# A change to a kernel

A Trainium2 kernel in raw Bass. Each change is traced through the code before it is run; then its result is given, and at the end why.

## The inputs

From the reference program:

~~~python
D_MODEL = 1024
BATCH = 1
SEQ = 1024
DEPTH = 1
DEC_BATCH = 1
DEC_SEQ = 256
PAST_LEN = 128
D_MIX = D_MODEL
HEAD_DIM = 64
D_ATTN = D_MIX // 2
N_HEADS = D_ATTN // HEAD_DIM
N_KV_HEADS = 2
Q_PER_KV = N_HEADS // N_KV_HEADS
D_KV = N_KV_HEADS * HEAD_DIM
D_CONV = D_MIX - D_ATTN
CONV_WIDTH = 31
CONV_PAD = CONV_WIDTH // 2
D_IN = D_ATTN + 2 * D_KV + 2 * D_CONV
N_EXPERTS = 16
CAPACITY_FACTOR = 2
D_EXPERT = D_MODEL
GRID_W = 64
ROPE_THETA = 10000.0
ROPE_AXIS_DIM = HEAD_DIM // 2
Q_BLOCK = 128
EPS = 1e-6
kernel_name = "hybrid_conformer_axialgqa_ec_moe_encoder"
_drawn_inputs = setup_inputs
def setup_inputs(seed: int = 0) -> dict:
    key = jax.random.key(seed)
    ks = jax.random.split(key, 24)
    f32 = jnp.float32
    nrm = lambda k, shape, sc: jax.random.normal(k, shape, f32) * sc
    D = D_MODEL
    return {
        "x_prompt": nrm(ks[0], (BATCH, SEQ, D), 1.0),
        "x_sample": nrm(ks[1], (DEC_BATCH, DEC_SEQ, D), 1.0),
        "c_prompt": nrm(ks[2], (BATCH, D), 1.0),
        "c_sample": nrm(ks[3], (DEC_BATCH, D), 1.0),
        "ada_w": nrm(ks[4], (DEPTH, D, 6 * D), 0.5 * D ** -0.5),
        "ada_b": nrm(ks[5], (DEPTH, 6 * D), 0.02),
        "norm_mix": 1.0 + nrm(ks[6], (DEPTH, D), 0.05),
        "w_in": nrm(ks[7], (DEPTH, D, D_IN), D ** -0.5),
        "q_norm": 1.0 + nrm(ks[8], (DEPTH, HEAD_DIM), 0.05),
        "k_norm": 1.0 + nrm(ks[9], (DEPTH, HEAD_DIM), 0.05),
        "conv_w": nrm(ks[10], (DEPTH, CONV_WIDTH, 1, D_CONV), CONV_WIDTH ** -0.5),
        "conv_b": nrm(ks[11], (DEPTH, D_CONV), 0.02),
        "conv_ln_g": 1.0 + nrm(ks[12], (DEPTH, D_CONV), 0.05),
        "conv_ln_b": nrm(ks[13], (DEPTH, D_CONV), 0.02),
        "w_out": nrm(ks[14], (DEPTH, D_MIX, D), D_MIX ** -0.5),
        "norm_ffn": 1.0 + nrm(ks[15], (DEPTH, D), 0.05),
        "w_router": nrm(ks[16], (DEPTH, D, N_EXPERTS), D ** -0.5),
        "w_gate": nrm(ks[17], (DEPTH, N_EXPERTS, D, D_EXPERT), D ** -0.5),
        "w_up": nrm(ks[18], (DEPTH, N_EXPERTS, D, D_EXPERT), D ** -0.5),
        "w_down": nrm(ks[19], (DEPTH, N_EXPERTS, D_EXPERT, D), D_EXPERT ** -0.5),
    }
def setup_inputs(seed=0):
    import zlib
    import numpy as np
    out = dict(_drawn_inputs(seed))
    spreads = {}
    factors = {'ada_b': 3.94,
     'norm_mix': 6.786,
     'q_norm': 8.0,
     'k_norm': 8.0,
     'conv_b': 8.0,
     'conv_ln_g': 7.046,
     'conv_ln_b': 8.0,
     'norm_ffn': 5.212}
    for name, (base, spread) in spreads.items():
        noise = np.random.default_rng([zlib.crc32(name.encode()), seed]).standard_normal(out[name].shape)
        drawn = base * np.exp(spread * noise) if base else spread * noise
        out[name] = __import__('jax').numpy.asarray(drawn.astype(out[name].dtype))
    for name, factor in factors.items():
        out[name] = (out[name] * factor).astype(out[name].dtype)
    return out
~~~

## The kernel

This version passes the check below. Parts that the changes do not touch are left out, as marked.

~~~python
from contextlib import ExitStack
import numpy as np
import concourse.bass as bass
from concourse import mybir
F32 = mybir.dt.float32
F32R = mybir.dt.float32r
U32 = mybir.dt.uint32
ACT = mybir.ActivationFunctionType
ALU = mybir.AluOpType
AX = mybir.AxisListType
P = 128
D = 1024
KC = D // P
SP_TOK, SS_TOK = 1024, 256
TOK = SP_TOK + SS_TOK
NT = TOK // P
NPAIR = NT // 2
HD = 64
NH = 8
NKV = 2
QPK = NH // NKV
DA = NH * HD
DKV = NKV * HD
DC = D - DA
CC = DC // P
TAPS = 31
# ... lines 27 to 42 left out
PROMPT_TILES = SP_TOK // P
SHIFT1, SCALE1, GATE1, SHIFT2, SCALE2, GATE2 = (i * KC for i in range(6))
ADA_BLOCK = 512
STRIP = 32
ADA_SETS = ((SHIFT1, 4), (GATE1, 4), (SCALE2, 4))
ROW_C, ROW_NMIX, ROW_NFFN, ROW_CB, ROW_LG, ROW_LB, ROW_AB = 0, 16, 24, 32, 36, 40, 44
ROWS = ROW_AB + 48
def encoder_layer(nc, x_p, x_s, c_p, c_s, ada_w, ada_b, norm_mix, w_in, q_norm, k_norm, conv_w, conv_b,
# ... lines 51 to 56 left out
    Z1 = small + 16384
    Z2 = Z1 + 81920
    Z3 = Z2 + 93184
    at = {"small": small}
    def put(name, shape, dt, offset):
        return nc.alloc_sbuf_tensor_at(name, shape, dt, offset=offset)
# ... lines 63 to 68 left out
    ident = keep("ident", [P, P])
# ... lines 70 to 82 left out
    negmax = keep("negmax", [P, 4])
# ... lines 84 to 103 left out
    taps_row = put("taps_row", [TAPS, DC], F32, Z3 + 512)
    gains = put("gains", [P, 2, HD], F32, Z3 + 2560)
    ngains = put("ngains", [P, 2, HD], F32, Z3 + 3072)
    cos_sb = put("cos_sb", [P, 8, HD // 2], F32, Z3 + 4096)
    sin_sb = put("sin_sb", [P, 8, HD // 2], F32, Z3 + 5120)
# ... lines 109 to 115 stand in the diff
    sq = put("sq", [P, 10, HD], F32, Z3 + 15360)
    rot1 = sq
    rot2 = put("rot2", [P, 10, HD], F32, Z3 + 17920)
    sig = put("sig", [P, 2, 2 * P], F32, Z2 + 4096 * (SP_TOK // P - 2))
    ada2_at = [Z1, Z1 + 8192] + [Z1 + 32768 + 8192 * i for i in range(KC - 2)]
    ada2 = [put(f"ada2_{k}", [P, 4 * ADA_BLOCK], F32, ada2_at[k]) for k in range(KC)]
    c_at = (Z3, Z3 + 4096, Z3 + 10240)
    c_t = [put(f"c_t{i}", [P, CC, n], F32, c_at[i]) for i, (_, n) in enumerate(SPANS)]
    w_out_sb = put("w_out_sb", [P, KC, D], F32, Z1)
# ... lines 125 to 133 stand in the diff
    x_again = put("x_again", [P, 2, D], F32, Z1 + 32768)
    x1 = put("x1", [P, 2, D], F32, Z1 + 40960)
    xn2 = put("xn2", [P, 2, D], F32, Z1 + 49152)
    h2_t = put("h2_t", [P, KC, 2 * P], F32, Z2 + 65536)
    w_hi = put("w_hi", [P, KC, D], F32R, Z2)
# ... lines 139 to 161 left out
    STREAM = NPH * KC
    RING = STREAM // 2
# ... lines 164 to 173 left out
    gate2_p = put("gate2_p", [P, D], F32, Z3 + 16384)
# ... lines 175 to 183 left out
    gate2_s = put("gate2_s", [P, D // 4], F32, at["small"])
    bias_rows = put("bias_rows", [8, D // 4], F32, at["small"] + 8192)
    assert at["small"] + 8192 + D <= Z1
    with ExitStack() as ctx:
        two = [ctx.enter_context(nc.psum_tensor(f"banks{2 * i}", [P, 2, 512], F32)) for i in range(4)]
        def bank(k):
            return two[k // 2][:, k % 2, :]
        def sem(name):
            return ctx.enter_context(nc.semaphore(name))
# ... lines 193 to 201 left out
        fills_made = sem("fills_made")
# ... lines 203 to 207 left out
        rows_ready = sem("rows_ready")
# ... lines 209 to 219 left out
        t_free = [sem(f"t_free{i}") for i in range(2)]
# ... lines 221 to 233 left out
        high_ready = sem("high_ready")
        bias_rows_loaded = sem("bias_rows_loaded")
# ... lines 236 to 242 stand in the diff
        turned = sem("turned")
# ... lines 244 to 252 stand in the diff
        var_ready = sem("var_ready")
        root_ready = sem("root_ready")
# ... lines 255 to 263 left out
        mix_gated = sem("mix_gated")
# ... lines 265 to 306 left out
        chunk_used = sem("chunk_used")
# ... lines 308 to 321 left out
        gate2_made = sem("gate2_made")
        gate2_ready = sem("gate2_ready")
        strip_no_made = sem("strip_no_made")
        pe_steps = sem("pe_steps")
        act_steps = sem("act_steps")
        pool_steps = sem("pool_steps")
        turn_at = {}
        n_turns = [0]
# ... lines 330 to 343 left out
        def pair(p):
            return (p + NPAIR - 1) % NPAIR
        def tile(q):
            return 2 * pair(q // 2) + q % 2
# ... lines 348 to 352 left out
        def attention_phases():
            n = 0
            for t0, nt in ((0, SP_TOK // P), (SP_TOK // P, SS_TOK // P)):
                for j in range(NKV):
                    yield j, t0, nt, n
                    n += nt
# ... lines 359 to 376 stand in the diff
            o = P * (q - (PROMPT_TILES, 0, FIRST // P)[s])
            return t_mix[:, :, P * q:P * (q + 1)], t_c[s][:, :, o:o + P]
        block = ctx.enter_context(nc.Block())
        @block.sync
        def _(sp):
            for r, src, n in ((ROW_C, c_p[0], KC), (ROW_C + KC, c_s[0], KC), (ROW_NMIX, norm_mix[0], KC),
                              (ROW_NFFN, norm_ffn[0], KC), (ROW_CB, conv_b[0], CC), (ROW_LG, ln_g[0], CC),
                              (ROW_LB, ln_b[0], CC), (ROW_AB, ada_b[0], 6 * KC)):
                sp.dma_start(rows[r:r + n, :], src.rearrange("(k q) -> k q", q=P)).then_inc(rows_loaded, 16)
            sp.dma_start(taps_row[:, :], conv_w[0, :, 0, :]).then_inc(rows_loaded, 16)
# ... lines 387 to 427 left out
            def load_gate_up(e, h, before=None):
                for i in range(KC // 2):
                    if before is not None:
                        sp.wait_ge(chunk_used, before + KC * h + 2 * i + 2)
                    pair = slice(2 * i, 2 * i + 2)
                    sp.dma_start(raw[h][:, pair, 0:D // 2], gate_view[e, h, :, pair, :]).then_inc(raw_loaded[2 * h + i // 2], 16)
                    sp.dma_start(raw[h][:, pair, D // 2:D], up_view[e, h, :, pair, :]).then_inc(raw_loaded[2 * h + i // 2], 16)
            def load_down(e, before=None):
                for i in range(KC // 2):
                    if before is not None:
                        sp.wait_ge(chunk_used, before + 2 * KC + 2 * i + 2)
                    pair = slice(2 * i, 2 * i + 2)
                    sp.dma_start(raw[2][:, pair, :], down_view[e, :, pair, :]).then_inc(raw_loaded[4 + i // 2], 16)
# ... lines 441 to 447 stand in the diff
                if p == NPAIR - 1:
                    sp.wait_ge(mix_ready, NT)
                    load_gate_up(0, 0)
                for a in range(2):
# ... lines 452 to 454 left out
                    sp.wait_ge(x1_ready, q + 1)
                    sp.dma_start(dst_y[P * a:P * (a + 1), :], x1[:, a, :]).then_inc(y_stored[a], 16)
                    sp.wait_ge(xn2_ready, q + 1)
                    sp.dma_start(dst_n[P * a:P * (a + 1), :], xn2[:, a, :]).then_inc(xn_stored[a], 16)
# ... lines 459 to 466 left out
        def _(pool):
# ... lines 468 to 474 left out
            pool.memset(a_t[:, :, 0:A_PROMPT], 0.0).then_inc(fills_made, 1)
            pool.memset(a_t[:, :, A_PROMPT + SP_TOK:A_SAMPLE], 0.0).then_inc(fills_made, 1)
            pool.memset(a_t[:, :, A_SAMPLE + SS_TOK:A_ROW], 0.0).then_inc(fills_made, 1)
            pool.wait_ge(fills_made, 5)
            for j in range(4):
                if j:
                    pool.wait_ge(strip_no_made, j)
                pool.memset(strip_no[STRIP * j:STRIP * (j + 1), :], float(j)).then_inc(strip_no_made, 1)
            pool.wait_ge(strip_no_made, 4)
            pool.memset(flip[:, :], 0.0).then_inc(flip_made, 1)
# ... lines 485 to 491 stand in the diff
                if q:
                    pool.wait_ge(rotated, q)
                pool.tensor_tensor(sq[:, :, :], qk[a][:, :, :], qk[a][:, :, :], ALU.mult).then_inc(sq_ready, 1)
# ... lines 495 to 498 left out
                for b in range(2):
                    for g, h0, nh in ((0, 0, NH), (1, NH, NKV)):
# ... lines 501 to 528 stand in the diff
            for q in range(NT):
                p, a = q // 2, q % 2
                pool.wait_ge(x_reloaded, 16 * (p + 1))
                pool.wait_ge(mix_gated, q + 1)
                pool.tensor_tensor(x1[:, a, :], x1[:, a, :], x_again[:, a, :], ALU.add).then_inc(x1_ready, 1)
            def fetch(e, n):
                pool.tensor_copy(i_now[:, 0:1], i_top_p[:, bass.ds(e, 1)]).then_inc(idx_copied, 1)
                pool.tensor_copy(i_now[0:CAP_S, 1:2], i_top_s[0:CAP_S, bass.ds(e, 1)]).then_inc(idx_copied, 1)
                pool.wait_ge(idx_copied, n)
                pool.sem_inc(pool_steps, 1)
# ... lines 539 to 545 stand in the diff
            pool.sem_inc(ye_free, 1)
            fetch(0, 2)
            y_s_strips = y_s[0].rearrange("t (j c) -> (t j) c", j=4)
            def expert(e, more):
# ... lines 550 to 553 left out
                pool.tensor_copy(i_now[:, 2:3], i_top_p[:, bass.ds(e, 1)]).then_inc(idx_copied, 1)
                pool.tensor_copy(i_now[:, 3:4], i_row_s[:, bass.ds(e, 1)]).then_inc(idx_copied, 1)
# ... lines 556 to 570 left out
        def _(act):
# ... lines 572 to 592 left out
            def x_out(p, i):
                n = turn_at["x", p] + i
                act.wait_ge(t_ready[n % 2], n // 2 + 1)
                for c in range(2):
                    k = 2 * i + c
                    last = act.activation(h_t[:, (p + 1) % 2, k, :], bank(n % 2)[:, 256 * c:256 * (c + 1)], ACT.Identity,
                                          scale=a1[:, k, group(pair(p)):group(pair(p)) + 1],
                                          bias=mod[:, SHIFT1 + k, group(pair(p)):group(pair(p)) + 1])
# ... lines 601 to 613 left out
            def copies(p, a):
# ... lines 615 to 618 left out
                act.wait_ge(qkv_ready, 2 * q + 1)
# ... lines 620 to 626 stand in the diff
            def sigmoid(p, i):
                n = CC * p + i
                act.wait_ge(u_ready, n + 1)
# ... lines 630 to 636 stand in the diff
            x_out(0, 2)
# ... lines 638 to 662 left out
            def squares(s):
                for c in range(CC):
                    act.wait_ge(centred, CC * s + c + 1)
                    act.activation(sq_c[s][:, c, :], c_t[s][:, c, :], ACT.Square).then_inc(squared, 1)
# ... lines 667 to 671 left out
            def silu_span(s):
                for c in range(CC):
                    act.wait_ge(scaled, CC * s + c + 1)
                    act.activation(c_t[s][:, c, :], c_t[s][:, c, :], ACT.Silu, scale=cols[:, ROW_LG + c:ROW_LG + c + 1],
                                   bias=cols[:, ROW_LB + c:ROW_LB + c + 1]).then_inc(conv_out, 1)
            def gate_row_out(n):
                act.wait_ge(gate_rows_ready, n + 1)
                act.activation(gate1_row[:, n // 2, 512 * (n % 2):512 * (n % 2) + 512], bank(4 + n % 2), ACT.Copy).then_inc(gate_rows_copied, 1)
# ... lines 680 to 686 left out
            copy_rows(2)
# ... lines 688 to 751 stand in the diff
                a = q % 2
# ... lines 753 to 758 left out
                act.activation(xn2[:, a, :], x1[:, a, :], ACT.Square, accum_out=ss_x[:, 0:1]).then_inc(x1_squared, 1)
                act.wait_ge(x1_squared, q + 1)
                act.activation(rt_x[:, 0:1], ss_x[:, 0:1], ACT.Sqrt, scale=1.0 / D, bias=eps_col[:, :]).then_inc(x1_root, 1)
            def h2_out(p):
                if p:
                    act.wait_ge(logits_ready, p)
                for i in range(0, 4, 2):
                    n = 4 * p + i
                    act.wait_ge(t2_ready[n % 2], n // 2 + 1)
                    for c in range(2):
                        k = 2 * i + c
                        last = act.activation(h2_t[:, k, :], bank(4 + n % 2)[:, 256 * c:256 * (c + 1)], ACT.Identity,
                                              scale=a2[:, k, group(p):group(p) + 1],
                                              bias=mod[:, SHIFT2 + k, group(p):group(p) + 1])
# ... lines 773 to 787 left out
                act.activation(v, v, ACT.Exp).then_inc(router_exp, 1)
# ... lines 789 to 797 stand in the diff
            def split_high(e, c):
                ph, k = c // KC, c % KC
                act.wait_ge(raw_loaded[c // 4], (32 if ph == 2 else 64) * (e + 1))
                act.wait_ge(chunk_used, STREAM * e + c + 1)
                act.activation(high[c % RING][:, :], raw[ph][:, k, :], ACT.Copy).then_inc(hi_ready, 1)
# ... lines 803 to 805 left out
            def silu_rows(e, h):
                act.wait_ge(chunk_used, RING + STREAM * e + KC * (h + 1))
# ... lines 808 to 820 left out
            def x_high(e, h):
                act.wait_ge(x_scaled, 2 * e + h + 1)
                act.activation(x_hi[:, 4 * h:4 * h + 4, :], x_full[:, 4 * h:4 * h + 4, :], ACT.Copy).then_inc(x_hi_ready, 1)
            act.wait_ge(mix_ready, NT)
            for c in range(5):
                split_high(0, c)
            for a in range(2):
                act.wait_ge(xn_stored[a], 16 * NPAIR)
# ... lines 829 to 834 stand in the diff
            x_high(0, 1)
# ... lines 836 to 869 left out
        def _(pe):
# ... lines 871 to 987 left out
            def mod_row(out, row, bias_row, c, n):
                m = out.shape[0]
                pe.matmul(out, ident[:, row:row + 1].to_broadcast([P, m]), mod_rows[:, c:c + n], start=True, stop=False)
                for i in range(n // 256):
                    last = pe.matmul(out[:, 256 * i:256 * (i + 1)], ident[0:8, bias_row + i:bias_row + i + 1].to_broadcast([8, m]),
                                     bias_rows[:, :], start=False, stop=(i == n // 256 - 1))
                return last
# ... lines 995 to 1020 left out
            for n in (last_turn - 1, last_turn):
# ... lines 1022 to 1036 stand in the diff
                pe.wait_ge(probs_ready, n + 1)
                kk = nk // 2
                for half in range(2):
                    pe.wait_ge(turn_bank_free, 2 * n + half + 1)
                    for k in range(kk):
# ... lines 1042 to 1099 stand in the diff
                    pe.wait_ge(mix_gated, q - 1)
                attn, conv = tile_parts(mix_lo, c_lo, q)
# ... lines 1102 to 1121 left out
            def route(p):
# ... lines 1123 to 1126 left out
                for k in range(KC):
                    last = pe.matmul(bank(6)[0:NE, 0:2 * P], router[:, k, :], h2_t[:, k, :], start=(k == 0), stop=(k == KC - 1))
# ... lines 1129 to 1135 stand in the diff
                project_out(2 * p, 1)
                if p:
# ... lines 1138 to 1154 left out
            for i in range(HT):
                last = pe.transpose(bank(4)[0:RANKED, P * i:P * (i + 1)], aff_h[:, i, :, :].rearrange("p h e -> p (h e)"), ident[:, :])
            last.then_inc(aff_turned, 1)
# ... lines 1158 to 1169 stand in the diff
            turn_logits(NPAIR - 1, NPAIR)
            pe.wait_ge(aff_ready, 2)
            for t in range(SP_TOK // P, NT):
# ... lines 1173 to 1178 stand in the diff
            for i in range(2):
                last = pe.transpose(bank(0)[:, 2 * RANKED + NE * i:2 * RANKED + NE * (i + 1)],
                                    top_s4[:, i, :, :].rearrange("e j q -> e (j q)"), ident[0:NE, 0:NE])
# ... lines 1182 to 1244 left out
            def expert(e, more):
# ... lines 1246 to 1279 left out
                    strips(e + 1, 0)
                for k in range(4, KC):
# ... lines 1282 to 1288 stand in the diff
            strips(0, 0)
            with pe.Fori(0, NE - 1) as e:
# ... lines 1291 to 1293 left out
        def _(dve):
            dve.wait_ge(cols_turned, 1)
            dve.tensor_copy(cols[:, :], bank(0)[:, 0:ROWS]).then_inc(cols_ready, 1)
            dve.tensor_copy(taps[:, :, :], bank(0)[:, 128:128 + CC * TAPS].rearrange("p (c t) -> p c t", c=CC)).then_inc(cols_ready, 1)
            dve.wait_ge(gains_loaded, 64)
            dve.tensor_scalar(gains[:, 0, :], gains[:, 0, :], HD ** -0.5, None, ALU.mult).then_inc(gains_scaled, 1)
# ... lines 1300 to 1322 left out
            def mod_cols(s, turned=7):
                c0, nb = ADA_SETS[s]
                for j in range(nb):
                    c = c0 + 4 * j
                    bias = cols[:, ROW_AB + c:ROW_AB + c + 4].unsqueeze(2).to_broadcast([P, 4, 2])
# ... lines 1328 to 1382 left out
            def tap(s, c, k):
                o, n = SPANS[s]
                if isinstance(k, int) and k == 0:
                    dve.tensor_scalar(c_t[s][:, c, :], a_t[:, c, o:o + n], taps[:, c, 0:1], cols[:, ROW_CB + c:ROW_CB + c + 1],
                                      ALU.mult, ALU.add).then_inc(conv_done[s], 1)
                else:
                    dve.wait_ge(conv_done[s], k * CC + (c + 1 - CC))
                    dve.scalar_tensor_tensor(out=c_t[s][:, c, :], in0=a_t[:, c, bass.ds(k + o, n)], scalar=taps[:, c, bass.ds(k, 1)],
                                             in1=c_t[s][:, c, :], op0=ALU.mult, op1=ALU.add).then_inc(conv_done[s], 1)
            def some_taps(s, first, last):
                for i in range(first, last):
                    tap(s, i % CC, i // CC)
            BESIDE = 40
            S_TAPS, A_TAPS = ((0, 0), (0, 70), (70, 124), (124, 124), (124, 124)), ((0, 0), (0, 0), (0, 12), (12, 68), (68, 124))
            def beside(p, first, last):
                if p:
                    todo = [(0, i) for i in range(*S_TAPS[p])] + [(1, i) for i in range(*A_TAPS[p])]
                    n = len(todo)
                    for s, i in todo[n * first // BESIDE:n * last // BESIDE]:
                        tap(s, i % CC, i // CC)
            x_out(0, 1)
            x_out(0, 3)
            for p in range(NPAIR):
# ... lines 1406 to 1412 stand in the diff
                    low_out(p - 1, 0, 0)
                    low_out(p - 1, 0, 1)
# ... lines 1415 to 1458 left out
            AHEAD = 7
# ... lines 1460 to 1472 left out
            def maximum(n, h, nk):
                dve.wait_ge(scores_ready, n + 1)
                dve.tensor_reduce(negmax[:, h:h + 1], two[h % 2][:, :, :].rearrange("p b n -> p (b n)")[:, 0:P * nk], AX.X,
                                  ALU.max, negate=True).then_inc(max_ready, 1)
# ... lines 1477 to 1479 left out
            def tile_low(q):
                dve.wait_ge(s_hi_ready, q + 1)
                attn, conv = tile_parts(mix_t, c_t, q)
# ... lines 1483 to 1550 stand in the diff
                a = q % 2
# ... lines 1552 to 1556 left out
                dve.tensor_tensor(x1[:, a, :], two[a][:, :, :].rearrange("p b n -> p (b n)"), gate1_row[:, g, :], ALU.mult).then_inc(mix_gated, 1)
# ... lines 1558 to 1753 left out
def rope_tables():
    pos = np.arange(SP_TOK)
    inv = (10000.0 ** (-np.arange(0, HD // 2, 2, dtype=np.float32) / np.float32(HD // 2))).astype(np.float32)
# ... lines 1757 to 1777 left out
~~~

## The check

Each version is built for the chip and then run in the instruction-level simulator with its race detector on. The run must end, and the outputs must be finite and agree with the reference within bounds. A version can fail by a data race, a semaphore race, a deadlock, NaN or inf, wrong values, a read of memory that it has not written, or a refusal by the build. The simulator fills memory that was never written with NaN and refuses most reads of bytes that still belong to an earlier tile. The race detector takes semaphore waits and drains, with what follows from them, as order. Queue order serves between TensorE's matmuls and transposes, except in the row-tile case below; on another engine it does not order a compute instruction's write after an earlier compute instruction's read, whatever the distance. It also counts as data races, when nothing orders them, two engines on one PSUM bank and 32-partition quadrant, reads included; two matmuls from different row tiles of one tiling mode into one bank and quadrant; and two Pool instructions in which different Q7 cores both read or both write the same 16 partitions, the cores being counted from each operand's start partition. A wait on an engine's compute instruction covers its earlier compute instructions. Most reads of SBUF or PSUM bytes last written under another tensor's name are refused, padding included.

## Change 1, to the kernel above

~~~diff
--- before.py
+++ after.py
@@ -109,7 +109,7 @@
     q_st = put("q_st", [P, NT, NH, P], F32R, Z2)
     k_hi = put("k_hi", [P, NKV, TOK], F32R, Z2 + 40960)
     k_lo = put("k_lo", [P, NKV, TOK], F32R, Z2 + 51200)
-    v_one = put("v_one", [P, NT, NKV, HD + 1], F32, Z2 + 61440)
+    v_rows = put("v_rows", [P, NT, NKV, HD], F32, Z2 + 61440)
     a_t = put("a_t", [P, CC, A_ROW], F32, Z2 + 71680)
     junk = put("junk", [P, 2, 2, D], F32, Z1 + 8192)
     qk = [put(f"qk{i}", [P, 10, HD], F32, Z3 + 10240 + 2560 * i) for i in range(2)]
@@ -125,9 +125,10 @@
     probs = put("probs", [P, 2, SP_TOK], F32, Z1 + 32768)
     probs_t = put("probs_t", [P, KC, QPK, P], F32, Z1 + 40960)
     mix_t = put("mix_t", [P, CC, TOK], F32, Z1 + 57344)
-    q_now = put("q_now", [P, 2, P], F32R, Z1 + 77824)
-    out_rows = put("out_rows", [P, QPK, HD], F32, Z1 + 78848)
-    rsum = put("rsum", [P, QPK, 1], F32, Z1 + 79872)
+    inv_rows = put("inv_rows", [P, 2, P], F32, Z1 + 77824)
+    inv_t = put("inv_t", [QPK, P], F32, Z1 + 78848)
+    sums = put("sums", [P, 2, QPK], F32, Z1 + 79360)
+    inv = put("inv", [P, 2, QPK], F32, Z1 + 79392)
     sq_c = [put(f"sq_c{i}", [P, CC, SPANS[i][1]], F32, o) for i, o in enumerate((Z1 + 16384, Z1 + 20480, Z1 + 45056))]
     rt_c = [put(f"rt_c{i}", [P, SPANS[i][1]], F32, o) for i, o in enumerate((Z1 + 26624, Z1 + 27648, Z2 + 88064))]
     rs_c = [put(f"rs_c{i}", [P, SPANS[i][1]], F32, o) for i, o in enumerate((Z1 + 29184, Z1 + 30208, Z2 + 90624))]
@@ -236,7 +237,6 @@
         gate_rows_ready = sem("gate_rows_ready")
         gate_rows_copied = sem("gate_rows_copied")
         conv_done = [sem(f"conv_done{s}") for s in range(len(SPANS))]
-        q_copied = sem("q_copied")
         scores_ready = sem("scores_ready")
         max_ready = sem("max_ready")
         probs_ready = sem("probs_ready")
@@ -244,9 +244,11 @@
         turn_bank_free = sem("turn_bank_free")
         weighed = sem("weighed")
         sums_inverted = sem("sums_inverted")
-        out_divided = sem("out_divided")
-        out_turned = sem("out_turned")
-        out_copied = sem("out_copied")
+        inv_turned = sem("inv_turned")
+        inv_t_copied = sem("inv_t_copied")
+        inv_spread = sem("inv_spread")
+        inv_rows_copied = sem("inv_rows_copied")
+        mixed = sem("mixed")
         mean_ready = sem("mean_ready")
         centred = sem("centred")
         squared = sem("squared")
@@ -359,18 +361,10 @@
         phases = list(attention_phases())
         STEPS = sum(ph[2] for ph in phases)
         HEADS_ALL = STEPS * QPK
-        def steps_of(eng, nt, step):
-            step(0, True, False)
-            if nt > 2:
-                with eng.Fori(1, nt - 1) as r:
-                    step(r, False, False)
-            step(nt - 1, False, True)
-        def last_tile(i, l, first):
-            j, t0, _, s0 = phases[i]
-            if first:
-                pj, pt0, pnt, _ = phases[i - 1]
-                return s0 - 1, pt0 + pnt - 1, pj
-            return l + (s0 - 1), l + (t0 - 1), j
+        steps = [(j, t0 + l, t0, nt, l) for j, t0, nt, _ in phases for l in range(nt)]
+        assert len(steps) == STEPS
+        def mixed_by(q):
+            return (phases[1][3] + q if q < PROMPT_TILES else phases[3][3] + q - PROMPT_TILES) + 1
         STAT_BANK = (((3, 0, SS_TOK),), ((6, 0, FIRST),), ((1, 0, 512), (3, 512, SP_TOK - FIRST)))
         def tile_parts(t_mix, t_c, q):
             s = 0 if q >= PROMPT_TILES else 1 if q < FIRST // P else 2
@@ -441,7 +435,7 @@
             for p in range(NPAIR):
                 if p == 0:
                     sp.wait_ge(conv_out, 3 * CC)
-                    sp.wait_ge(out_copied, STEPS + 1)
+                    sp.wait_ge(mixed, STEPS)
                 else:
                     sp.wait_ge(x1_ready, 2 * p)
                 sp.dma_start(x_again[:, :, :], x_rows(p)).then_inc(x_reloaded, 16)
@@ -485,7 +479,6 @@
             pool.wait_ge(flip_made, 1)
             pool.affine_select(out=flip[:, :], in_=flip[:, :], compare_op=ALU.not_equal, fill=1.0,
                                base=1 - P, pattern=[[1, P]], channel_multiplier=1).then_inc(flip_made, 1)
-            pool.memset(v_one[:, :, :, HD:HD + 1], 1.0).then_inc(fills_made, 1)
             for q in range(NT):
                 a = q % 2
                 pool.wait_ge(qkv_copied, 2 * q + 2)
@@ -501,28 +494,6 @@
                         t = tab[:, g:g + 1, :, b].to_broadcast([P, nh, HD // 2])
                         last = pool.tensor_tensor(out[:, h0:h0 + nh, :, b], even[:, h0:h0 + nh, :, 1 - b], t, ALU.mult)
                 last.then_inc(rot2_ready, 1)
-            for n in (n_turns[0] - 2, n_turns[0] - 1):
-                pool.wait_ge(t_free[n % 2], n // 2 + 1)
-            pool.wait_ge(rows_ready, 3)
-            def copy_q(n, h, t, head):
-                if n is not None:
-                    pool.wait_ge(scores_ready, n - 1)
-                pool.tensor_copy(q_now[:, h % 2, :], q_st[:, t, head, :]).then_inc(q_copied, 1)
-            j0, t0, _, _ = phases[0]
-            copy_q(None, 0, t0, j0 * QPK)
-            copy_q(None, 1, t0, j0 * QPK + 1)
-            for i, (j, t0, nt, s0) in enumerate(phases):
-                follow = (phases[i + 1][0], phases[i + 1][1]) if i + 1 < len(phases) else None
-                def ahead(l, first, last):
-                    n = (l + s0) * QPK
-                    copy_q(n + 2, 2, l + t0, j * QPK + 2)
-                    copy_q(n + 3, 3, l + t0, j * QPK + 3)
-                    nxt = follow if last else (j, l + (t0 + 1))
-                    if nxt is not None:
-                        nj, tile = nxt
-                        copy_q(n + 4, 0, tile, nj * QPK)
-                        copy_q(n + 5, 1, tile, nj * QPK + 1)
-                steps_of(pool, nt, ahead)
             for span in range(len(SPANS)):
                 pool.wait_ge(conv_done[span], CC * TAPS)
             pool.memset(aff_h[:, :, 1, :], 0.0).then_inc(padding_made, 1)
@@ -539,7 +510,7 @@
                 pool.indirect_dma_start(xg_s[:, :], None, xn_s, bass.IndirectOffsetOnAxis(i_now[0:CAP_S, 1:2], axis=0)).then_inc(gathered_s, 16)
                 pool.indirect_dma_start(xg_p[:, :], None, xn_p, bass.IndirectOffsetOnAxis(i_now[:, 0:1], axis=0)).then_inc(gathered_p, 16)
             pool.wait_ge(top_ready, 5)
-            pool.wait_ge(fills_made, 6)
+            pool.wait_ge(fills_made, 5)
             for a in range(2):
                 pool.wait_ge(xn_stored[a], 16 * NPAIR)
                 pool.wait_ge(y_stored[a], 16 * NPAIR)
@@ -620,7 +591,7 @@
                 act.activation(qk[a][:, 0:NH, :], bank(4 + a).rearrange("p (h d) -> p h d", h=NH), ACT.Copy).then_inc(qkv_copied, 1)
                 act.wait_ge(qkv_ready, 2 * q + 2)
                 act.activation(qk[a][:, NH:NH + NKV, :], bank(6 + a)[:, 0:DKV].rearrange("p (h d) -> p h d", h=NKV), ACT.Copy)
-                act.activation(v_one[:, tile(q), :, 0:HD], bank(6 + a)[:, DKV:2 * DKV].rearrange("p (h d) -> p h d", h=NKV),
+                act.activation(v_rows[:, tile(q), :, :], bank(6 + a)[:, DKV:2 * DKV].rearrange("p (h d) -> p h d", h=NKV),
                                ACT.Copy).then_inc(qkv_copied, 1)
                 act.wait_ge(sq_summed, q + 1)
                 act.activation(rt_q[:, a, :], ss_q[:, a, :], ACT.Sqrt, scale=1.0 / HD, bias=eps_col[:, :]).then_inc(q_root, 1)
@@ -630,7 +601,7 @@
                 if n >= 2:
                     act.wait_ge(u_gated, n - 1)
                 act.activation(sig[:, n % 2, :], bank(2 + n % 2)[:, 256:512], ACT.Sigmoid).then_inc(sig_ready, 1)
-            act.wait_ge(fills_made, 6)
+            act.wait_ge(fills_made, 5)
             square_x(0)
             act.wait_ge(scale_ready, 1)
             x_out(0, 0)
@@ -688,64 +659,68 @@
             act.sem_inc(turn_bank_free, 2)
             def exponent(n, h, nk):
                 act.wait_ge(max_ready, n + 1)
+                if n >= 2 * QPK:
+                    act.wait_ge(sums_inverted, n // QPK - 1)
                 act.activation(probs[:, h % 2, 0:P * nk], two[h % 2][:, :, :].rearrange("p b n -> p (b n)")[:, 0:P * nk], ACT.Exp,
-                               bias=negmax[:, h:h + 1]).then_inc(probs_ready, 1)
+                               bias=negmax[:, h:h + 1], accum_out=sums[:, n // QPK % 2, h:h + 1]).then_inc(probs_ready, 1)
             def probs_out(n, h, nk):
-                act.wait_ge(weighed, n + 1)
+                if n >= QPK:
+                    act.wait_ge(weighed, 2 * (n // QPK - 1) + h // 2 + 1)
                 for half in range(2):
                     act.wait_ge(turned, 2 * n + half + 1)
                     kk = nk // 2
                     act.activation(probs_t[:, kk * half:kk * half + kk, h, :],
                                    bank(4 + half)[:, 0:kk * P].rearrange("p (k q) -> p k q", k=kk), ACT.Copy).then_inc(turn_bank_free, 1)
-            def mix_out(step, t, j):
-                act.wait_ge(out_turned, step + 1)
-                act.sem_inc(act_steps, 1)
-                act.activation(mix_t[:, 2 * j:2 * j + 2, bass.ds(t * P, P)], bank(7)[:, 0:2 * P].rearrange("p (c q) -> p c q", c=2),
-                               ACT.Copy).then_inc(out_copied, 1)
+            def inv_t_out(s):
+                act.wait_ge(inv_turned, s + 1)
+                if s:
+                    act.wait_ge(inv_spread, s)
+                act.activation(inv_t[:, :], bank(7)[0:QPK, 256:256 + P], ACT.Copy).then_inc(inv_t_copied, 1)
+            def inv_rows_out(s):
+                act.wait_ge(inv_spread, s + 1)
+                if s:
+                    act.wait_ge(mixed, s)
+                act.activation(inv_rows[:, :, :], bank(7)[:, 0:2 * P].rearrange("p (c q) -> p c q", c=2), ACT.Copy).then_inc(inv_rows_copied, 1)
             def high_weights(k):
                 act.wait_ge(w_out_loaded, 16)
-                act.wait_ge(q_copied, SP_TOK // P * NKV * QPK)
+                act.wait_ge(scores_ready, SP_TOK // P * NKV * QPK)
                 act.activation(w_hi[:, k, :], w_out_sb[:, k, :], ACT.Copy).then_inc(w_hi_ready, 1)
             def tile_high(q):
                 if q >= 2:
                     act.wait_ge(mix_ready, q - 1)
-                act.wait_ge(out_copied, (phases[1][3] + q if q < PROMPT_TILES else phases[3][3] + q - PROMPT_TILES) + 2)
+                act.wait_ge(mixed, mixed_by(q))
                 act.wait_ge(conv_out, CC * (1 if q >= PROMPT_TILES else 2 if q < FIRST // P else 3))
                 attn, conv = tile_parts(mix_t, c_t, q)
                 act.activation(s_hi[:, q % 2, 0:CC, :], attn, ACT.Copy)
                 act.activation(s_hi[:, q % 2, CC:KC, :], conv, ACT.Copy).then_inc(s_hi_ready, 1)
             exponent(0, 0, phases[0][2])
-            for i, (j, t0, nt, s0) in enumerate(phases):
-                def soft(l, first, last):
-                    n = (l + s0) * QPK
-                    nxt_nk = nt if not last else phases[i + 1][2] if i + 1 < len(phases) else None
-                    for h in range(QPK):
-                        if h + 1 < QPK:
-                            exponent(n + h + 1, h + 1, nt)
-                        elif nxt_nk is not None:
-                            exponent(n + QPK, 0, nxt_nk)
-                        probs_out(n + h, h, nt)
-                        if h == 2 and not (first and i == 0):
-                            mix_out(*last_tile(i, l, first))
-                if t0 == 0:
-                    steps_of(act, nt, soft)
-                    if j == 0:
-                        silu_span(0)
-                        silu_span(1)
-                else:
-                    soft(0, True, False)
+            for s, (j, t, t0, nt, l) in enumerate(steps):
+                n = s * QPK
+                for h in range(QPK):
+                    if h + 1 < QPK:
+                        exponent(n + h + 1, h + 1, nt)
+                    elif s + 1 < STEPS:
+                        exponent(n + QPK, 0, steps[s + 1][3])
+                    if s and h == 1:
+                        inv_t_out(s - 1)
+                    if s and h == 3:
+                        inv_rows_out(s - 1)
+                    probs_out(n + h, h, nt)
+                if s == PROMPT_TILES - 1:
+                    silu_span(0)
+                    silu_span(1)
+                if t0 and l == 0:
                     for k in range(3 if j == 0 else 2):
                         high_weights(6 * j + k)
-                    soft(1, False, True)
-                    if j == 0:
-                        for k in range(3, 6):
-                            high_weights(k)
-                    if j == 1:
-                        tile_high(0)
-                        tile_high(1)
-                    if j == 0:
-                        squares(2)
-            mix_out(*last_tile(len(phases) - 1, phases[-1][2], False))
+                if t0 and l == 1 and j == 0:
+                    for k in range(3, 6):
+                        high_weights(k)
+                    squares(2)
+                if t0 and l == 1 and j == 1:
+                    tile_high(0)
+                    tile_high(1)
+            inv_t_out(STEPS - 1)
+            inv_rows_out(STEPS - 1)
             root(2)
             silu_span(2)
             def norm2(q):
@@ -789,9 +764,6 @@
             exp_logits(0, aff_h[:, :, 0:3:2, :])
             norm2(2 * NPAIR - 2)
             norm2(2 * NPAIR - 1)
-            act.wait_ge(gate2_made, 1)
-            act.activation(gate2_p[:, :], two[1][:, :, :].rearrange("p b n -> p (b n)"), ACT.Copy).then_inc(gate2_ready, 1)
-            act.activation(gate2_s[:, :], bank(1)[:, 0:D // 4], ACT.Copy).then_inc(gate2_ready, 1)
             h2_out(NPAIR - 1)
             logits_out(NPAIR - 1)
             exp_logits(1, aff_r[:, :, :])
@@ -829,6 +801,9 @@
                 act.wait_ge(y_stored[a], 16 * NPAIR)
             for c in range(5, KC):
                 split_high(0, c)
+            act.wait_ge(gate2_made, 1)
+            act.activation(gate2_p[:, :], two[1][:, :, :].rearrange("p b n -> p (b n)"), ACT.Copy).then_inc(gate2_ready, 1)
+            act.activation(gate2_s[:, :], bank(1)[:, 0:D // 4], ACT.Copy).then_inc(gate2_ready, 1)
             act.wait_ge(top_ready, 5)
             strips_x(0)
             x_high(0, 0)
@@ -1022,15 +997,16 @@
                 pe.wait_ge(t_free[n % 2], n // 2 + 1)
             pe.wait_ge(gate_rows_copied, 4)
             pe.wait_ge(root_ready, 2)
-            def scores(n, h, j, t0, nk, first=False):
-                pe.wait_ge(q_copied, n + 1)
-                if not first:
+            def scores(n):
+                j, t, t0, nk, _ = steps[n // QPK]
+                h = n % QPK
+                if n >= 2:
                     pe.wait_ge(probs_ready, n - 1)
                 k0 = P * t0
                 for c in range(0, P * nk, 512):
                     w = min(512, P * nk - c)
                     for part, ks in enumerate((k_hi, k_lo)):
-                        last = pe.matmul(two[h % 2][:, c // 512, 0:w], q_now[:, h % 2, :], ks[:, j, k0 + c:k0 + c + w],
+                        last = pe.matmul(two[h % 2][:, c // 512, 0:w], q_st[:, t, j * QPK + h, :], ks[:, j, k0 + c:k0 + c + w],
                                          start=(part == 0), stop=(part == 1))
                 last.then_inc(scores_ready, 1)
             def turn_probs(n, h, nk):
@@ -1042,58 +1018,54 @@
                         last = pe.transpose(bank(4 + half)[:, P * k:P * (k + 1)],
                                             probs[:, h % 2, P * (kk * half + k):P * (kk * half + k + 1)], ident[:, :])
                     last.then_inc(turned, 1)
-            def weigh(n, step, h, j, t0, nk):
-                pe.wait_ge(turn_bank_free, 2 * n + 4)
-                if h == 0:
-                    pe.wait_ge(out_divided, step + 1)
+            def weigh(s, pair):
+                j, t, t0, nk, _ = steps[s]
+                pe.wait_ge(turn_bank_free, 2 * (s * QPK + 2 * pair + 1) + 4)
+                if s >= 2 and pair == 0:
+                    pe.wait_ge(mixed, s - 1)
+                o = 256 * (s % 2) + P * pair
                 for k in range(nk):
-                    last = pe.matmul(bank(6)[:, (HD + 1) * h:(HD + 1) * (h + 1)], probs_t[:, k, h, :], v_one[:, t0 + k, j, :],
-                                     start=(k == 0), stop=(k == nk - 1))
+                    for i in range(2):
+                        last = pe.matmul(bank(6)[HD * i:HD * (i + 1), o:o + P], v_rows[:, t0 + k, j, :], probs_t[:, k, 2 * pair + i, :],
+                                         start=(k == 0), stop=(k == nk - 1))
                 last.then_inc(weighed, 1)
-            def turn_out(step):
-                pe.wait_ge(out_divided, step + 2)
-                pe.wait_ge(out_copied, step + 1)
-                for c in range(2):
-                    last = pe.transpose(bank(7)[:, P * c:P * (c + 1)],
-                                        out_rows[:, 2 * c:2 * c + 2, :].rearrange("q h d -> q (h d)"), ident[:, :])
-                last.then_inc(out_turned, 1)
-            pe.sem_inc(weighed, QPK)
-            pe.sem_inc(out_divided, 1)
-            pe.sem_inc(out_copied, 1)
-            j0, t00, nt0, _ = phases[0]
-            scores(0, 0, j0, t00, nt0, first=True)
-            scores(1, 1, j0, t00, nt0, first=True)
-            for i, (j, t0, nt, s0) in enumerate(phases):
-                def attend(l, first, last):
-                    step = l + s0
-                    n = step * QPK
-                    ahead = (j, t0, nt) if not last else phases[i + 1][0:3] if i + 1 < len(phases) else None
-                    behind = (j, t0, nt) if not first else phases[i - 1][0:3] if i else None
-                    for h in range(QPK):
-                        turn_probs(n + h, h, nt)
-                        if h < 2:
-                            scores(n + h + 2, h + 2, j, t0, nt)
-                        elif ahead is not None:
-                            scores(n + h + 2, h - 2, *ahead)
-                        if h:
-                            weigh(n + h - 1, step, h - 1, j, t0, nt)
-                        elif behind is not None:
-                            weigh(n - 1, step, QPK - 1, *behind)
-                        if h == 2 and behind is not None:
-                            turn_out(l + (s0 - 1))
-                if t0 == 0:
-                    steps_of(pe, nt, attend)
-                elif j == 0:
-                    attend(0, True, False)
-                    pe.wait_ge(probs_ready, s0 * QPK)
+            def turn_inv(s):
+                pe.wait_ge(sums_inverted, s + 1)
+                if s:
+                    pe.wait_ge(inv_t_copied, s)
+                pe.transpose(bank(7)[0:QPK, 256:256 + P], inv[:, s % 2, :], ident[:, :]).then_inc(inv_turned, 1)
+            def spread_inv(s):
+                pe.wait_ge(inv_t_copied, s + 1)
+                if s:
+                    pe.wait_ge(inv_rows_copied, s)
+                for h in range(QPK):
+                    i, c = h % 2, h // 2
+                    last = pe.matmul(bank(7)[HD * i:HD * (i + 1), P * c:P * (c + 1)], ident[0:QPK, h:h + 1].to_broadcast([QPK, HD]),
+                                     inv_t[:, :], start=True, stop=True)
+                last.then_inc(inv_spread, 1)
+            scores(0)
+            scores(1)
+            for s, (j, t, t0, nt, l) in enumerate(steps):
+                n = s * QPK
+                for h in range(QPK):
+                    turn_probs(n + h, h, nt)
+                    if s and h == 2:
+                        spread_inv(s - 1)
+                    if n + h + 2 < HEADS_ALL:
+                        scores(n + h + 2)
+                    if s and h == 0:
+                        turn_inv(s - 1)
+                        weigh(s - 1, 1)
+                    if h == 3:
+                        weigh(s, 0)
+                if t0 and j == 0 and l == 0:
+                    pe.wait_ge(probs_ready, s * QPK)
                     mean(2)
-                    attend(1, False, True)
-                else:
-                    attend(0, True, False)
+                if t0 and j == 1 and l == 0:
                     variance(2)
-                    attend(1, False, True)
-            weigh(HEADS_ALL - 1, STEPS - 1, QPK - 1, *phases[-1][0:3])
-            turn_out(STEPS - 1)
+            turn_inv(STEPS - 1)
+            weigh(STEPS - 1, 1)
+            spread_inv(STEPS - 1)
             pe.wait_ge(probs_ready, HEADS_ALL)
             def project_out(q, half):
                 if q >= 2:
@@ -1129,7 +1101,7 @@
                 last.then_inc(logits_ready, 1)
             pe.wait_ge(w_lo_ready, KC)
             pe.wait_ge(root_ready, 3)
-            pe.wait_ge(out_copied, STEPS + 1)
+            pe.wait_ge(mixed, STEPS)
             pe.wait_ge(router_loaded, 16)
             for p in range(NPAIR - 1):
                 project_out(2 * p, 0)
@@ -1158,12 +1130,6 @@
             project_out(2 * NPAIR - 2, 1)
             project_out(2 * NPAIR - 1, 0)
             project_out(2 * NPAIR - 1, 1)
-            pe.wait_ge(mix_gated, NT)
-            for h in range(2):
-                mod_row(two[1][:, h, :], STRIP * (2 + h), 4 + 2 * h, 0, 512)
-            for j in range(4):
-                last = mod_row(bank(1)[STRIP * j:STRIP * (j + 1), 0:256], STRIP * (2 + j // 2) + 1, 4 + j, 256 * (j % 2), 256)
-            last.then_inc(gate2_made, 1)
             pe.wait_ge(aff_copied, 1)
             turn_x1(NPAIR - 1)
             route(NPAIR - 1)
@@ -1173,6 +1139,13 @@
                 o = 256 + P * (t - SP_TOK // P)
                 last = pe.transpose(bank(7)[0:NE, o:o + P], aff_r[:, t - SP_TOK // P, :], ident[:, :])
             last.then_inc(aff_turned, 1)
+            pe.sem_inc(chunk_used, RING)
+            pe.wait_ge(mix_gated, NT)
+            for h in range(2):
+                mod_row(two[1][:, h, :], STRIP * (2 + h), 4 + 2 * h, 0, 512)
+            for j in range(4):
+                last = mod_row(bank(1)[STRIP * j:STRIP * (j + 1), 0:256], STRIP * (2 + j // 2) + 1, 4 + j, 256 * (j % 2), 256)
+            last.then_inc(gate2_made, 1)
             pe.wait_ge(top_float, 4)
             for i in range(2):
                 pe.transpose(bank(0)[:, RANKED * i:RANKED * (i + 1)], top_p[:, i, :], ident[0:RANKED, 0:RANKED])
@@ -1282,7 +1255,6 @@
                     down(e, k)
             pe.wait_ge(top_ready, 5)
             pe.wait_ge(gate2_ready, 2)
-            pe.sem_inc(chunk_used, RING)
             turn_xs(0)
             turn_x_rows(0)
             pe.wait_ge(xs_scaled, 1)
@@ -1406,7 +1378,7 @@
                 if p + 1 < NPAIR:
                     norm_x(p + 1)
                 if p == 1:
-                    dve.wait_ge(fills_made, 6)
+                    dve.wait_ge(fills_made, 5)
                 gate_u(p, 0)
                 beside(p, 0, 4)
                 if p:
@@ -1483,68 +1455,53 @@
                 attn_lo, conv_lo = tile_parts(mix_lo, c_lo, q)
                 dve.tensor_tensor(attn_lo, attn, s_hi[:, q % 2, 0:CC, :].bitcast(F32), ALU.subtract)
                 dve.tensor_tensor(conv_lo, conv, s_hi[:, q % 2, CC:KC, :].bitcast(F32), ALU.subtract).then_inc(s_lo_ready, 1)
-            def divide(step):
-                dve.wait_ge(weighed, step * QPK + 2 * QPK)
-                o = bank(6)[:, 0:QPK * (HD + 1)].rearrange("q (h d) -> q h d", h=QPK)
-                dve.reciprocal(rsum[:, :, :], o[:, :, HD:HD + 1]).then_inc(sums_inverted, 1)
-                dve.wait_ge(sums_inverted, step + 1)
-                dve.tensor_tensor(out_rows[:, :, :], o[:, :, 0:HD], rsum[:, :, :].to_broadcast([P, QPK, HD]), ALU.mult).then_inc(out_divided, 1)
-            maximum(0, 0, phases[0][2])
-            maximum(1, 1, phases[0][2])
-            for i, (j, t0, nt, s0) in enumerate(phases):
-                def between(l, first, last):
-                    n = (l + s0) * QPK
-                    nxt_nk = nt if not last else phases[i + 1][2] if i + 1 < len(phases) else None
-                    def chunks(k, c0, c1):
-                        for c in range(c0, c1):
-                            tap(2, c, k)
-                    def step_taps(m):
-                        if t0:
-                            return
-                        if j == 0:
-                            k = 2 * l + AHEAD
-                            if m == 0:
-                                chunks(k, 0, 3)
-                            elif m == 1:
-                                chunks(k, 3, 4)
-                                chunks(k + 1, 0, 2)
-                            else:
-                                chunks(k + 1, 2, 4)
-                        else:
-                            k = l + (AHEAD + 2 * PROMPT_TILES)
-                            if m == 0:
-                                chunks(k, 0, 2)
-                            elif m == 1:
-                                chunks(k, 2, 3)
-                            else:
-                                chunks(k, 3, 4)
-                    maximum(n + 2, 2, nt)
-                    if not (first and i == 0):
-                        divide(l + (s0 - 1))
-                    step_taps(0)
-                    maximum(n + 3, 3, nt)
-                    step_taps(1)
-                    if nxt_nk is not None:
-                        maximum(n + 4, 0, nxt_nk)
-                    step_taps(2)
-                    if nxt_nk is not None:
-                        maximum(n + 5, 1, nxt_nk)
-                if t0 == 0:
-                    steps_of(dve, nt, between)
-                elif j == 0:
-                    between(0, True, False)
+            def invert(s):
+                dve.wait_ge(probs_ready, QPK * (s + 1))
+                if s >= 2:
+                    dve.wait_ge(inv_turned, s - 1)
+                dve.reciprocal(inv[:, s % 2, :], sums[:, s % 2, :]).then_inc(sums_inverted, 1)
+            def mix(s):
+                j, t = steps[s][0:2]
+                dve.wait_ge(inv_rows_copied, s + 1)
+                dve.wait_ge(weighed, 2 * s + 2)
+                o = 256 * (s % 2)
+                dve.tensor_tensor(mix_t[:, 2 * j:2 * j + 2, P * t:P * (t + 1)], bank(6)[:, o:o + 2 * P].rearrange("p (c q) -> p c q", c=2),
+                                  inv_rows[:, :, :], ALU.mult).then_inc(mixed, 1)
+            def maximum_of(n):
+                if n < HEADS_ALL:
+                    maximum(n, n % QPK, steps[n // QPK][3])
+            LATE = CC * (TAPS - AHEAD)
+            PROMPT_STEPS = NKV * PROMPT_TILES
+            maximum_of(0)
+            maximum_of(1)
+            for s, (j, t, t0, nt, l) in enumerate(steps):
+                n = s * QPK
+                def step_taps(m):
+                    if t0 == 0:
+                        first, last = (LATE * (3 * s + i) // (3 * PROMPT_STEPS) for i in (m, m + 1))
+                        some_taps(2, CC * AHEAD + first, CC * AHEAD + last)
+                maximum_of(n + 2)
+                if s >= 2:
+                    mix(s - 2)
+                step_taps(0)
+                maximum_of(n + 3)
+                step_taps(1)
+                maximum_of(n + 4)
+                step_taps(2)
+                invert(s)
+                maximum_of(n + 5)
+                if t0 and j == 0 and l == 0:
                     for k in range(3):
                         low_weights(k)
                     centre(2)
-                    between(1, False, True)
+                if t0 and j == 0 and l == 1:
                     for k in range(3, 6):
                         low_weights(k)
-                else:
-                    between(0, True, False)
+                if t0 and j == 1 and l == 0:
                     low_weights(6)
                     low_weights(7)
-                    between(1, False, True)
-            divide(STEPS - 1)
+            mix(STEPS - 2)
+            mix(STEPS - 1)
             tile_low(0)
             tile_low(1)
             def gate_mix(q):
~~~

### Trace

1. Hunks in order.
 - `v_one` (65 columns) becomes `v_rows` (64) at Z2+61440.
 - `q_now`, `out_rows` and `rsum` give way to `inv_rows`, `inv_t`, `sums` and `inv` at Z1+77824 and up.
 - `q_copied`, `out_divided`, `out_turned` and `out_copied` are replaced by `inv_turned`, `inv_t_copied`, `inv_spread`, `inv_rows_copied` and `mixed`.
 - `steps_of` gives way to the unrolled list `steps`.
 - SP waits on `mixed` before `x_again`.
 - Pool loses the ones memset and the q copies, so `fills_made` goes from 6 to 5.
 - ACT: `exponent` accumulates into `sums`; `inv_t_out` and `inv_rows_out` read bank 7; the gate2 copies move later.
 - PE: `scores` reads `q_st`; `weigh` writes bank 6 transposed; `turn_inv` and `spread_inv` write bank 7; the gate2 matmuls and the `chunk_used` increment move.
 - DVE: `invert` and `mix` replace `divide`, and taps are redistributed over steps.

2. Space. `inv_rows` takes 1024 bytes from 77824 to 78848, `inv_t` 512 to 79360, `sums` 32 to 79392 and `inv` 32 to 79424. All stay below Z2 = Z1+81920. `v_rows` needs 10*2*64*4 = 5120 bytes, fewer than before. The space holds.

3. Operand legality. `weigh` multiplies a stationary [128, 64] by a moving [128, 128] into partitions 0..63 or 64..127, with F32 on both sides. `turn_inv` transposes [128, 4] to [4, 128]. `spread_inv` has K = 4 on partitions 0..3 for both operands. `mix` has one PSUM input and one SBUF input, which VectorE accepts.

4. Does interleaving the two `start` groups in `weigh` lose a partial sum? The halves i = 0 and 1 write quadrants 0-1 and 2-3 of bank 6. The Trainium skill's PSUM page says that `first_mm` clears per bank and quadrant written, so groups in different quadrants are independent. The next pair starts only after the previous pair has stopped, and clearing bits leaves data in place. The sums survive.

5. Counts for `turn_bank_free`. ACT adds 2 first, then 2 per head. `weigh(s, pair)` waits for 2*(4s+2*pair+1)+4. For s=1, pair 1 that is 18 = 2+2*8, which means heads 0..7 copied. For pair 0 it is 14, heads 0..5. Both counts are right.

6. Does the ring deadlock? At s=1, DVE takes the maxima of heads 6 and 7, then 8, and runs `invert(1)` after `probs_ready` 8, given by `exponent(7)`. ACT's `exponent(8)` waits for `sums_inverted` >= 1, met by `invert(0)`. `inv_t_out(0)` waits for `inv_turned` 1, issued by PE at h=0. `spread_inv(0)` at h=2 waits for `inv_t_copied` 1, given at ACT h=1. `inv_rows_out(0)` at h=3 waits for `inv_spread` 1. `probs_out` of heads 4 and 5 waits for `weighed` 1, and of 6 and 7 for 2; `weigh(0,1)` is issued at h=0. At s=2, `mix(0)` needs `inv_rows_copied` 1 and `weighed` 2, both earlier, and `weigh(2,0)` needs `mixed` 1. The tail runs `turn_inv(19)`, `weigh(19,1)` and `spread_inv(19)` against `mix(18)` and `mix(19)`. No cycle appears.

7. Bank 7. ACT `inv_rows_out(s-1)` reads columns 0..255 while `turn_inv(s)` will write column 256 up. Before `turn_inv(s)`, PE has run `turn_probs(4s+4)`, which waits for `turn_bank_free` 2*(4s+4)+2 = 8s+10. That is reached only by ACT's `probs_out(4s+3)`, which follows `inv_rows_out(s-1)`. `inv_t_out` is bracketed by `inv_turned` and `inv_t_copied`. Bank 7 is ordered.

8. Bank 6. The two steps share one bank: `o = 256 * (s % 2)`. PE writes it in `weigh`, DVE reads all 128 partitions of it in `mix`. Is every write ordered against every read by bank, not just by columns? The only wait on the reader is `if s >= 2 and pair == 0: pe.wait_ge(mixed, s - 1)`.
 - Pair 0: `weigh(2,0)` is issued at PE step 2, h=3. `mix(1)` runs at DVE step 3 after `maximum_of(14)`, which needs `scores(14)`, issued at PE step 3, h=0, after `weigh(2,0)`. So that write comes before `mix(1)`. `mix(0)` came before it by `mixed` 1. This pair is ordered.
 - Pair 1: at PE step 2, h=0, the order is `turn_probs(8)`, `scores(10)`, `turn_inv(1)`, `weigh(1,1)`. At DVE step 2 the order is `maximum_of(10)`, then `mix(0)`. `maximum_of(10)` waits for `scores_ready` 11, so `mix(0)` can start as soon as `scores(10)` is done, exactly when PE goes on to `weigh(1,1)`.

9. What could order `weigh(1,1)` against `mix(0)`? `weigh(1,1)` waits for `turn_bank_free` 18, from ACT `probs_out(7)`. ACT had before that `inv_rows_out(0)`, which enables `mix(0)` but does not wait for it, its own `mixed` wait being skipped at s=0. `turn_inv(1)` waits for `sums_inverted` 2, from `invert(1)` in DVE step 1, which stands before `mix(0)`. `exponent(8)` needs `max_ready` 9, also step 1. In the other direction, `mix(0)` waits for `weighed` 2, that is `weigh(0,1)`, while `weigh(1,1)` raises it to 4. Neither side waits for the other. PE writes bank 6 columns 384..511 on all four quadrants while DVE reads columns 0..255 of the same quadrants.

10. The same in the middle: at step 10, `weigh(9,1)` waits for `turn_bank_free` 82 and `mix(8)` for `weighed` 18; `inv_rows_out(8)` waits for `mixed` 8, which is `mix(7)`. No link there either. At the end `mix(18)` and `weigh(19,1)` are unordered too, since `mix(18)` needs only `weighed` 38. The Trainium skill's PSUM page counts a TensorE write and a VectorE read on one bank and quadrant as a collision even at disjoint columns.

11. Remaining places. `sums` is reused after `sums_inverted`, and `inv` after `inv_turned`. `inv_rows` is overwritten after `mixed` s. The `mix_t` readers wait through `mixed_by(q)`: q=0 gives 9, the step of kv head 1, right by phase order. `chunk_used` rises earlier on PE, needed because ACT now splits chunks before the gate2 copies; the full placement of `high` is left out. `q_st` readiness for PE depends on omitted waits.

12. Weighing. Values and counts come out consistent and no cycle was found. The fault is the unordered pair in bank 6, `weigh(s,1)` against `mix(s-1)`, present from s=1 at every step and on any schedule, since the detector goes by order. The forecast is a data race by PSUM bank conflict.

Verdict before the run: it fails with a data race (chance of passing: 6 in 100).

### Result

The version failed with a data race.

~~~text
PsumBankConflict: PSUM bank conflict (core 0): DVE READ(banks6) and the earlier PE WRITE(banks6) both use PSUM bank 6, partitions 0-31, and nothing orders them: the earlier instruction is PE instruction #980 and engine DVE is only synchronized with PE instructions through #970.
Prior Instruction I-3466 :  PE Matmult out=[dt.float32@banks6_set+384:[[1024, 64], [1, 128]]] in=[dt.float32@probs_t_119_set+2304:[[4096, 128], [1, 128]], dt.float32@v_rows_98_set+512:[[1280, 128], [1, 64]]] start_tensor_calc=False stop_tensor_calc=False tile_size=(128, 64) tile_position=(0, 0) 
Current Instruction I-7618 : DVE TensorTensor wait:S[weighed]>=2 out=[dt.float32@mix_t_120_set:[[5120, 128], [1280, 2], [1, 128]]] in=[dt.float32@banks6_set:[[1024, 128], [1, 256]], dt.float32@inv_rows_121_set:[[256, 128], [1, 256]]] op=AluOpType.mult  update:S[mixed]++1
~~~

## Trying a fix

Steps 8 to 10: PE's I-3466 at banks6_set+384 is `weigh(1, 1)`; DVE's I-7618, waiting `weighed` >= 2, is `mix(0)`. Pair 1 must wait for `mixed`. The last step repeats the slip: `mix(18)` misses `weigh(19, 0)`, so `mix` must count the next pair 0.

~~~diff
--- before.py
+++ after.py
@@ -1022,6 +1022,6 @@
                 j, t, t0, nk, _ = steps[s]
                 pe.wait_ge(turn_bank_free, 2 * (s * QPK + 2 * pair + 1) + 4)
-                if s >= 2 and pair == 0:
-                    pe.wait_ge(mixed, s - 1)
+                if s + pair >= 2:
+                    pe.wait_ge(mixed, s - 1 + pair)
                 o = 256 * (s % 2) + P * pair
                 for k in range(nk):
@@ -1464,5 +1464,5 @@
                 j, t = steps[s][0:2]
                 dve.wait_ge(inv_rows_copied, s + 1)
-                dve.wait_ge(weighed, 2 * s + 2)
+                dve.wait_ge(weighed, min(2 * s + 3, 2 * STEPS))
                 o = 256 * (s % 2)
                 dve.tensor_tensor(mix_t[:, 2 * j:2 * j + 2, P * t:P * (t + 1)], bank(6)[:, o:o + 2 * P].rearrange("p (c q) -> p c q", c=2),
~~~

Bank 6 now alternates: `weigh(s+1, 0)`, then `mix(s)`, then `weigh(s+1, 1)`. The new risk is deadlock. `scores(4*s+6)` is issued before `weigh(s, 1)` waits for `mix(s-1)`, so `maximum_of` can pass; `weigh(s+1, 0)` needs only `mix(s-1)`. In the tail `mix(18)` waits for 39 and `mix(19)` for 40, both reachable. What remains is a fault hidden behind this one, perhaps in left-out lines around `high` or `q_st`. Chance of passing: 83 in 100.

The patched version failed with a data race.

~~~text
PsumBankConflict: PSUM bank conflict (core 0): PE WRITE(banks6) and the earlier Activation READ(banks6) both use PSUM bank 7, partitions 0-31, and nothing orders them: the earlier instruction is Activation instruction #449 and engine PE is only synchronized with Activation instructions through #448. Two engines may not access one 2048-byte PSUM bank within the same 32-partition quadrant at the same time, reads included and whether or not their bytes overlap (here partitions 0-127 on Activation and 0-3 on PE): the bank is one single-ported RAM per partition and the hardware does not arbitrate. On trn2 the NEFF runs to completion and NRT reports TRAINIUM_NC_ERROR_TYPE_PSUM_COLLISION (NRT_EXEC_COMPLETED_WITH_ERR, code 1004), a colliding read can return corrupted data and a colliding Activation or DVE write is mostly dropped; measured for every pairing of a PE write, an Activation read or write and a DVE read or write in one block, clean across quadrants and across banks. Order the two with a semaphore wait, or put them on different banks. (neuron-cc's scheduler fences such pairs, in a p
~~~

### A second try, on top of the first

The bank 6 pair is gone; a second fault, which it hid, now shows in bank 7. PE writes partitions 0-3, as `turn_inv` does; Activation instruction #449 reads 0-127, as `inv_rows_out` does. Step 7 orders them by `turn_probs(4s+4)`, which exists only inside the loop. In the tail, `turn_inv(STEPS - 1)` follows `turn_probs(79)`, whose wait for 160 counts heads up to 78. ACT's #448 is then the second copy of `probs_out(78)`, and #449 is `inv_rows_out(18)`, next at h=3. The added unrolled tail call sets it off. `turn_inv` must wait for `inv_rows_copied` itself: one line there serves every step, and `spread_inv` already has that wait but comes too late.

~~~diff
--- before.py
+++ after.py
@@ -1034,4 +1034,5 @@
                 if s:
                     pe.wait_ge(inv_t_copied, s)
+                    pe.wait_ge(inv_rows_copied, s)
                 pe.transpose(bank(7)[0:QPK, 256:256 + P], inv[:, s % 2, :], ident[:, :]).then_inc(inv_turned, 1)
             def spread_inv(s):
~~~

The count s means `inv_rows_out(s-1)` is done. Inside the loop that already follows from `turn_bank_free`; in the tail 19 is reached from `spread_inv(18)` at h=2 and `mixed` 18, both ahead of the wait, so no cycle arises. The later writers of banks 6 and 7 follow `mixed` 20. The remaining risk is a further fault after attention, in the moved gate2 lines or in left-out code around `high`. Chance of passing: 85 in 100.

The patched version passed the check.

The pass confirms the three hunks together; the patched version was not run on a chip. Only the third hunk was run as a single difference; the first two always ran together, so `mix(18)` against `weigh(19, 0)` rests on the code. The patch cures both faults, giving up the overlap of `mix(s-1)` with `weigh(s, 1)`. Bank 7 could be mended at the tail call alone. "needs only `mix(s-1)`" is false: `weigh(s+1, 0)` also waits for `turn_bank_free`.

## Why change 1 failed

The deciding rule is per bank and quadrant, reads included: it is in the second run's message and on the Trainium skill's PSUM page. Before the change both banks had a full handshake: `weigh` at h == 0 waited for `out_divided`, `divide` for all the heads' `weighed`, and `turn_out` for `out_copied`. The second fault's rule is that an order borrowed from the next iteration's wait ends with the loop, so the tail needs its own.

If the accesses overlap on a chip, the run is harmed too: that page measures collision errors and wrong reads even at disjoint columns. No version was run there.

The trace in hindsight. Steps 8 and 9 decided it, naming the pair that the first run reported. Step 10's counts recount correctly as well: 82, 18, 8 and 38, with 20 steps.

Steps 7 and 8 are false at the last step, which their general arguments do not cover. Step 7 leans on a next `turn_probs`, which `turn_inv(19)` does not have; the second run reported that pair. Step 8 leans on a maximum of a later head, which does not stand before `mix(18)`, so step 10 is incomplete in naming only `weigh(19,1)` there, and step 12 in naming only `weigh(s,1)` against `mix(s-1)`. The first run stopped before either place.

Step 11 left `q_st` readiness to omitted waits. The patched version keeps that read unchanged and passes, so that doubt is settled for the simulator, as is the one about `high` and the earlier `chunk_used` increment. The absence of a cycle in step 6 is borne out by the pass too, with the added waits in place.

To carry over. When two engines use one PSUM bank and quadrant, as with an accumulator double-buffered by columns inside one bank, check each PE write there, every pair and not only the guarded one, for a wait or a chain of waits that orders it against each access of the other engine. Check the last step and the tail separately, since an order that comes from the next step's waits is missing there.
